# A change to a kernel

A Trainium2 kernel in Tile. Each change is traced through the code before it is run; then its result is given, and at the end why.

## The inputs

From the reference program:

~~~python
D_MODEL = 1024
BATCH = 1
SEQ = 1024
DEPTH = 2
N_AB_LAYERS = (DEPTH + 1) // 2
N_C_LAYERS = DEPTH // 2
RG_WIDTH = D_MODEL
RG_BLOCKS = 8
RG_BLOCK_DIM = RG_WIDTH // RG_BLOCKS
RG_CONV = 4
RG_C = 8.0
HG_WIDTH = D_MODEL
HG_HEAD_DIM = 128
HG_HEADS = HG_WIDTH // HG_HEAD_DIM
HG_CHUNK = 64
AB_IN_WIDTH = 2 * RG_WIDTH + 4 * HG_WIDTH
AB_MIX_WIDTH = RG_WIDTH + HG_WIDTH
AB_SPLITS = [RG_WIDTH, 2 * RG_WIDTH, 2 * RG_WIDTH + HG_WIDTH,
             2 * RG_WIDTH + 2 * HG_WIDTH, 2 * RG_WIDTH + 3 * HG_WIDTH]
RW_WIDTH = 2 * D_MODEL
RW_HEAD_DIM = 64
RW_HEADS = RW_WIDTH // RW_HEAD_DIM
RW_LORA = 64
RMS_EPS = 1e-6
GN_EPS = 64e-5
kernel_name = "hybrid_rglru_hgrn2_rwkv7_trunk"
_first_inputs = setup_inputs
_narrow_inputs = setup_inputs
~~~

The reference program's inputs, by name, type and shape:

~~~text
x: float32 [1, 1024, 1024]
ab_norm_g: float32 [1, 1024]
ab_w_in: float32 [1, 1024, 6144]
rg_conv_w: float32 [1, 4, 1024]
rg_conv_b: float32 [1, 1024]
rg_w_a: float32 [1, 8, 128, 128]
rg_b_a: float32 [1, 1024]
rg_w_x: float32 [1, 8, 128, 128]
rg_b_x: float32 [1, 1024]
rg_lambda: float32 [1, 1024]
hg_lb_logits: float32 [2, 1024]
hg_norm_g: float32 [1, 128]
ab_w_out: float32 [1, 2048, 1024]
c_norm_g: float32 [1, 1024]
c_mu: float32 [1, 6, 1024]
c_w_r: float32 [1, 1024, 2048]
c_w_k: float32 [1, 1024, 2048]
c_w_v: float32 [1, 1024, 2048]
c_w_g: float32 [1, 1024, 2048]
c_w0: float32 [1, 2048]
c_w1: float32 [1, 1024, 64]
c_w2: float32 [1, 64, 2048]
c_a0: float32 [1, 2048]
c_a1: float32 [1, 1024, 64]
c_a2: float32 [1, 64, 2048]
c_k_k: float32 [1, 2048]
c_k_a: float32 [1, 2048]
c_r_k: float32 [1, 32, 64]
c_lnx_g: float32 [1, 2048]
c_lnx_b: float32 [1, 2048]
c_w_o: float32 [1, 2048, 1024]
final_g: float32 [1024]
~~~

## The kernel

This version passes the check below. Parts that the changes do not touch are left out, as marked.

~~~python
import math
from contextlib import ExitStack
import concourse.bass as bass
import concourse.tile as tile
from concourse import mybir
from concourse.masks import make_identity
from concourse._compat import with_exitstack
F32 = mybir.dt.float32
F32R = mybir.dt.float32r
U32 = mybir.dt.uint32
AF = mybir.ActivationFunctionType
ALU = mybir.AluOpType
AX = mybir.AxisListType
PSUM = bass.MemoryType.PSUM
DRAM = bass.MemoryType.DRAM
P = 128
T = 1024
D = 1024
TH = 512
NK = D // P
NCH = TH // 64
NPAIR = 16
KAPPA = math.exp(-0.5)
@with_exitstack
def trunk_kernel(ctx: ExitStack, tc: tile.TileContext, I, out, dbg=None):
    nc = tc.nc
    V, S, G, PE = nc.vector, nc.scalar, nc.gpsimd, nc.tensor
    mult, add, sub = ALU.mult, ALU.add, ALU.subtract
    cp = ctx.enter_context(tc.tile_pool(name="cp", bufs=1))
    wp = ctx.enter_context(tc.tile_pool(name="wp", bufs=3))
    bigs = ExitStack()
    big = [bigs.enter_context(tc.tile_pool(name="big", bufs=16))]
    pp = [bigs.enter_context(tc.tile_pool(name="pp", bufs=1, space=PSUM))]
    nb_ = [dict(g=3, m=2, q=2, e=1)]
    dp = ctx.enter_context(tc.tile_pool(name="dp", bufs=1, space=DRAM))
    def bank(tag):
        return lambda name: pp[0].tile([P, 512], F32, tag=tag, bufs=nb_[0][tag], name=name)
    pg, pm, pe_, pq_, pb_, ps_, ph_, py_ = (bank(t) for t in "gmeqbshy")
    def after(later, earlier):
        tc.add_manual_dep(later.ins, earlier.ins.name,
                          mybir.DependencyInfo(mybir.DependencyClass.NoSync, mybir.DependencyReason.DATA),
                          reason="order of activation tables")
    setup = ExitStack()
    tp = setup.enter_context(tc.tile_pool(name="tp", bufs=1))
    ident = cp.tile([P, P], F32, name="ident")
    make_identity(nc, ident)
    onesr = cp.tile([P, P], F32R, name="onesr")
    bd = cp.tile([P, P], F32, name="bd")
    triu = cp.tile([P, P], F32, name="triu")
    rwm = cp.tile([P, P], F32, name="rwm")
    cols = cp.tile([P, 4], F32, name="cols")
# ... lines 52 to 55 left out
    sm64 = cp.tile([P, TH], F32, name="sm64")
# ... lines 57 to 60 left out
    strict = tp.tile([P, P], F32, name="strict")
    G.affine_select(out=strict, in_=triu, compare_op=ALU.is_ge, fill=0.0, base=-1,
                    pattern=[[1, P]], channel_multiplier=-1)
    G.affine_select(out=triu, in_=triu, compare_op=ALU.is_ge, fill=0.0, base=0,
                    pattern=[[1, P]], channel_multiplier=-1)
# ... lines 66 to 68 left out
    tmpc = tp.tile([P, P], F32, name="tmpc")
# ... lines 70 to 73 left out
    cent = cp.tile([P, P], F32, name="cent")
    V.scalar_tensor_tensor(cent, tmpc, -1.0 / 64, ident, op0=mult, op1=add)
    blk = tp.tile([P, P], F32, name="blk")
    G.memset(blk, 1.0)
    bd16 = cp.tile([P, P], F32, name="bd16")
    bd3 = blk.rearrange("p (b t) -> p b t", t=16)
    G.affine_select(out=bd16.rearrange("p (b t) -> p b t", t=16), in_=bd3, compare_op=ALU.is_ge, fill=0.0,
                    base=0, pattern=[[-16, 8], [0, 16]], channel_multiplier=1)
    G.affine_select(out=bd16.rearrange("p (b t) -> p b t", t=16), in_=bd16.rearrange("p (b t) -> p b t", t=16),
                    compare_op=ALU.is_ge, fill=0.0, base=15, pattern=[[16, 8], [0, 16]], channel_multiplier=-1)
    bmz2 = cp.tile([P, P], F32, name="bmz2")
# ... lines 85 to 94 left out
    for gi, grp in enumerate(groups):
        n = sum(r for _, r in grp)
        rows = tp.tile([P, P], F32, name=f"rows{gi}")
# ... lines 98 to 111 left out
        pt = cp.tile([P, P], F32, name=f"prm{gi}")
# ... lines 113 to 119 left out
    small = cp.tile([P, 12, 8], F32, name="small")
    e_, y_, y2, hh, sp8, spn8, q0, q1, lb, omlb, q2, q3 = (small[:, i, :] for i in range(12))
    S.activation(e_, lam, AF.Abs)
    S.activation(e_, e_, AF.Exp, scale=-1.0)
    V.tensor_scalar(y_, e_, 2.0, None, op0=add)
    V.reciprocal(y_, y_)
    V.tensor_tensor(y_, y_, e_, op=mult)
    V.tensor_tensor(y2, y_, y_, op=mult)
    V.tensor_scalar(hh, y2, 1.0 / 17, 1.0 / 15, op0=mult, op1=add)
    for c in (13, 11, 9, 7, 5, 3, 1):
        V.tensor_tensor(hh, hh, y2, op=mult)
        V.tensor_scalar(hh, hh, 1.0 / c, None, op0=add)
    V.tensor_tensor(hh, hh, y_, op=mult)
    V.tensor_scalar(q0, lam, -1.0, 0.0, op0=mult, op1=ALU.max)
    V.scalar_tensor_tensor(q0, hh, 2.0, q0, op0=mult, op1=add)
    V.tensor_scalar(sp8, q0, 8.0, None, op0=mult)
# ... lines 136 to 142 left out
    V.tensor_tensor(q3, q3, q2, op=add)
    V.reciprocal(q3, q3)
    V.tensor_tensor(lb, q2, q3, op=mult)
    V.tensor_scalar(omlb, lb, -1.0, 1.0, op0=mult, op1=add)
    eye = cp.tile([64, 16, 16], F32, name="eye")
# ... lines 148 to 150 left out
    bm64 = cp.tile([P, 64], F32, name="bm64")
    V.tensor_tensor(bm64, bd16[:, 0:64], bd16[:, 64:128], op=add)
    bmz = cp.tile([P, 32], F32, name="bmz")
# ... lines 154 to 156 left out
    kam1 = cp.tile([P, 16], F32, name="kam1")
    V.tensor_scalar(kam1, prm["c_k_a"], -1.0, 1.0, op0=mult, op1=add)
    y0d = dp.tile([16, P, T], F32, name="y0d")
    h1d = dp.tile([T, D], F32, name="h1d")
    u1d = dp.tile([2, P, NK, TH], F32, name="u1d")
    rd = dp.tile([2, NPAIR, P, TH], F32, name="rd")
    gd = dp.tile([2, NPAIR, P, TH], F32, name="gd")
    vd = dp.tile([2, NPAIR, P, TH], F32, name="vd")
    y1d = dp.tile([16, P, T], F32, name="y1d")
    cd = dp.tile([2, NPAIR, P, TH], F32, name="cd")
    ad = dp.tile([2, NPAIR, P, TH], F32, name="ad")
    def load_w(src, k, c, name):
        k2 = k // 2
        v = src.rearrange("(k p) c -> p k c", p=P)
        hs, ls = [], []
        for q in range(2):
            ks = slice(q * k2, (q + 1) * k2)
            st = wp.tile([P, k2, c], F32, tag="wst", bufs=2, name=f"wst_{name}")
            nc.sync.dma_start(st, v[:, ks])
            h, l = wsplit(st, k2, c, name)
            hs += [h[:, i] for i in range(k2)]
            ls += [l[:, i] for i in range(k2)]
        return hs, ls
    def wsplit(st, k2, c, name):
        h = wp.tile([P, k2, c], F32R, tag="wH", bufs=3, name=f"wH_{name}")
        l = wp.tile([P, k2, c], F32R, tag="wL", bufs=3, name=f"wL_{name}")
        S.copy(h, st)
        V.tensor_tensor(l, st, h.bitcast(F32), op=sub)
        return h, l
    def xtiles(name):
        return ([big[0].tile([P, TH], F32R, tag="xH", name=f"{name}H{k}") for k in range(NK)],
                [big[0].tile([P, TH], F32R, tag="xL", name=f"{name}L{k}") for k in range(NK)])
    def gemm(ps, w, xh, xl):
        h, l = w
        for k in range(NK):
            PE.matmul(ps, h[k], xh[k], start=(k == 0), stop=False)
            PE.matmul(ps, h[k], xl[k], start=False, stop=False)
            PE.matmul(ps, l[k], xh[k], start=False, stop=(k == NK - 1))
    def rms_rstd(pool, ss, n, width, name):
        v = pool.tile([P, n], F32, tag="rs_v", bufs=2, name=f"rsv_{name}")
        r = pool.tile([P, n], F32, tag="rs_r", bufs=2, name=f"rsr_{name}")
        t = pool.tile([P, n], F32, tag="rs_t", bufs=2, name=f"rst_{name}")
        V.tensor_scalar(v, ss, 1.0 / width, 1e-6, op0=mult, op1=add)
        S.activation(r, v, AF.Sqrt)
        V.reciprocal(r, r)
        V.tensor_tensor(t, r, r, op=mult)
        V.tensor_tensor(t, t, v, op=mult)
        V.tensor_scalar(t, t, -0.5, 1.5, op0=mult, op1=add)
        V.tensor_tensor(r, r, t, op=mult)
        return r
    def split(pool, x, shape, tag, name, bufs=2):
        h = pool.tile(shape, F32R, tag=tag + "h", bufs=bufs, name=f"{name}_h")
        l = pool.tile(shape, F32R, tag=tag + "l", bufs=bufs, name=f"{name}_l")
        S.copy(h, x)
        G.tensor_tensor(l, x, h.bitcast(F32), op=sub)
        return h, l
    def out_proj(hf, yd, W, finish):
# ... lines 214 to 218 left out
        for q in range(16):
            st = wp.tile([P, TH], F32, tag="wst", bufs=2, name="yst")
# ... lines 221 to 240 left out
    with tc.tile_pool(name="pre", bufs=1) as pre:
        for hf in range(2):
            ss = pre.tile([P, 4], F32, tag="ss", bufs=2, name=f"ss{hf}")
            xts = []
            for tb in range(4):
                xt = pre.tile([P, D], F32, tag="xt", bufs=6, name=f"xt{tb}")
                r0 = hf * TH + tb * P
                (nc.sync if tb % 2 else nc.scalar).dma_start(xt, x2[r0:r0 + P, :])
                jk = pre.tile([P, D], F32, tag="jk", bufs=2, name="jk")
# ... lines 250 to 266 left out
    w0 = l0.enter_context(tc.tile_pool(name="w0", bufs=1))
    def W0(tag, name=None, bufs=1, shape=(P, TH), dtype=F32):
        return w0.tile(list(shape), dtype, tag=tag, bufs=bufs, name=name or tag)
# ... lines 270 to 276 left out
    hg_state = {}
    def wblock(c0, name):
        return load_w(Win[:, c0:c0 + P], NK, P, name)
    def rg_block(n):
        wxa = wblock(n * P, "xa")
        wa = W0("wa", bufs=2, shape=(P, P))
# ... lines 283 to 305 left out
        for hf in range(2):
# ... lines 307 to 334 left out
            nc.sync.dma_start(y0d[n, :, hf * TH:(hf + 1) * TH], y)
    def hg_block(n):
        lbc, omc = lb[:, n:n + 1], omlb[:, n:n + 1]
        wf = wblock(3072 + n * P, "f")
# ... lines 339 to 384 left out
        for hf in range(2):
# ... lines 386 to 397 left out
            V.copy_predicated(sc.rearrange("p (b t) -> p b t", t=P),
                              triu.bitcast(U32).unsqueeze(1).broadcast_to([P, 4, P]),
                              psc.rearrange("p (b t) -> p b t", t=P))
            pkv = pq_("pkv")
            for b in range(4):
                bs = slice(b * P, (b + 1) * P)
                PE.matmul(pkv[:, bs], kt[:, bs], vt[:, bs], start=True, stop=True)
            po = pe_("po")
            for b in range(4):
                bs = slice(b * P, (b + 1) * P)
                first = hf == 0 and b == 0
                sm = None
# ... lines 410 to 413 left out
                if not first:
                    PE.matmul(po[:, bs], sm, qd[:, bs], start=False, stop=True)
                nst = W0("st", bufs=3, shape=(P, P))
                if first:
# ... lines 418 to 430 left out
            pvr = pm("pvr")
            PE.matmul(pvr, onesr, sqh, start=True, stop=False)
            PE.matmul(pvr, onesr, sql, start=False, stop=True)
            S.activation(sq, pvr, AF.Ln, scale=1.0 / P, bias=eps6)
            S.activation(sq, sq, AF.Exp, scale=-0.5)
            V.tensor_tensor(sq, po, sq, op=mult)
            y = W0("y", bufs=2)
            G.tensor_tensor(y, sq, sg, op=mult)
            nc.sync.dma_start(y0d[8 + n, :, hf * TH:(hf + 1) * TH], y)
    for n in range(8):
        rg_block(n)
        hg_block(n)
    l0.close()
    with tc.tile_pool(name="e0", bufs=1) as e0:
        for hf in range(2):
            ht = e0.tile([P, 4, D], F32, tag="ht", bufs=1, name=f"ht{hf}")
            for tb in range(4):
                r0 = hf * TH + tb * P
                nc.scalar.dma_start(ht[:, tb, :], x2[r0:r0 + P, :])
            def fin0(tb, cs, acc):
                V.tensor_tensor(ht[:, tb, cs], acc, ht[:, tb, cs], op=add)
            out_proj(hf, y0d, I["ab_w_out"][0], fin0)
            ss = e0.tile([P, 4], F32, tag="ss", bufs=2, name=f"ss1{hf}")
            for tb in range(4):
                r0 = hf * TH + tb * P
                nc.sync.dma_start(h1d[r0:r0 + P, :], ht[:, tb, :])
                jk = e0.tile([P, D], F32, tag="jk", bufs=2, name="jk")
                S.activation(jk, ht[:, tb, :], AF.Square, accum_out=ss[:, tb:tb + 1])
            rstd = rms_rstd(e0, ss, 4, D, f"h{hf}")
            hs = []
            for tb in range(4):
                hh_ = e0.tile([P, D], F32, tag="hs", bufs=4, name=f"hs{tb}")
                V.tensor_scalar(hh_, ht[:, tb, :], rstd[:, tb:tb + 1], None, op0=mult)
                hs.append(hh_)
            for k in range(NK):
                ps = pm("hT")
                for tb in range(4):
                    PE.transpose(ps[:, tb * P:(tb + 1) * P], hs[tb][:, k * P:(k + 1) * P], ident)
                uk = e0.tile([P, TH], F32, tag="uk", bufs=3, name="uk")
                S.activation(uk, ps, AF.Copy, scale=prm["c_norm_g"][:, k:k + 1])
                nc.sync.dma_start(u1d[hf, :, k, :], uk)
    if dbg is not None and "h1" in dbg:
        nc.sync.dma_start(dbg["h1"], h1d)
        return
    hr = (slice(0, 64), slice(64, 128))
    ur = (slice(64, 128), slice(0, 64))
    sper = cp.tile([P, NPAIR, 64], F32, name="sper")
    lor = []
    def shifted(pool, hf, k, tu="u", td="dl"):
        u = pool.tile([P, TH + 1], F32, tag=tu, bufs=2 if tu == "u" else 1, name="u")
        nc.sync.dma_start(u[:, 1:], u1d[hf, :, k, :])
        if hf == 0:
            G.memset(u[:, 0:1], 0.0)
        else:
            nc.sync.dma_start(u[:, 0:1], u1d[0, :, k, TH - 1:TH])
        dl = pool.tile([P, TH], F32, tag=td, bufs=1, name="dl")
        G.tensor_tensor(dl, u[:, 0:TH], u[:, 1:TH + 1], op=sub)
        return u[:, 1:TH + 1], dl
    def mix(x, u, dl, i, k, xh, xl):
        V.scalar_tensor_tensor(x, dl, prm["c_mu"][:, i * 8 + k:i * 8 + k + 1], u, op0=mult, op1=add)
        S.copy(xh, x)
        G.tensor_tensor(xl, x, xh.bitcast(F32), op=sub)
    with tc.tile_pool(name="gr", bufs=1) as gr:
        ws = []
        for w1 in ("c_w1", "c_a1"):
            hs, ls = [], []
            v = I[w1][0].rearrange("(k p) c -> p k c", p=P)
            for q in range(2):
                st = wp.tile([P, 4, P], F32, tag="wst", bufs=2, name="l1st")
                for d in range(2):
                    nc.sync.dma_start(st[:, :, d * 64:(d + 1) * 64], v[:, q * 4:q * 4 + 4])
                h = gr.tile([P, 4, P], F32R, name=f"{w1}h{q}")
                l = gr.tile([P, 4, P], F32R, name=f"{w1}l{q}")
                S.copy(h, st)
                V.tensor_tensor(l, st, h.bitcast(F32), op=sub)
                hs += [h[:, i] for i in range(4)]
                ls += [l[:, i] for i in range(4)]
            ws.append((hs, ls))
        for hf in range(2):
            pss = [pm("lora"), pm("lora")]
            for k in range(NK):
                u, dl = shifted(gr, hf, k)
                for j, i in ((0, 1), (1, 4)):
                    xh = gr.tile([P, TH], F32R, tag="lxh", bufs=2, name="lxh")
                    xl = gr.tile([P, TH], F32R, tag="lxl", bufs=2, name="lxl")
                    mix(gr.tile([P, TH], F32, tag="xm", bufs=2, name="xm"), u, dl, i, k, xh, xl)
                    h, l = ws[j]
                    PE.matmul(pss[j], h[k], xh, start=(k == 0), stop=False)
                    PE.matmul(pss[j], h[k], xl, start=False, stop=False)
                    PE.matmul(pss[j], l[k], xh, start=False, stop=(k == NK - 1))
            fl = gr.tile([P, TH], F32R, name=f"lorl{hf}")
            fs = []
            for j, act in ((0, AF.Tanh), (1, AF.Copy)):
                f = gr.tile([P, TH], F32, tag="lf", bufs=2, name="lf")
                S.activation(f, pss[j], act)
                fh = gr.tile([P, TH], F32R, name=f"lorh{hf}{j}")
                S.copy(fh, f)
                V.tensor_tensor(fl[hr[j]], f[hr[j]], fh[hr[j]].bitcast(F32), op=sub)
                fs.append(fh)
            lor.append((fs, fl))
        for j, W in ((0, I["c_w2"][0]), (1, I["c_a2"][0])):
            for q in range(4):
                st = wp.tile([P, 512], F32, tag="wst", bufs=2, name="l2st")
                for d in range(2):
                    nc.sync.dma_start(st[d * 64:(d + 1) * 64, :], W[:, q * 512:(q + 1) * 512])
                hl = wp.tile([P, 512], F32R, tag="wH", bufs=3, name="l2hl")
                S.copy(hl, st)
                h2 = wp.tile([P, 512], F32R, tag="wL", bufs=3, name="l2h")
                V.tensor_copy(h2[0:64], hl[0:64].bitcast(F32))
                V.tensor_tensor(h2[64:128], st[64:128], hl[64:128].bitcast(F32), op=sub)
                for pq in range(4):
                    p = q * 4 + pq
                    cs = slice(pq * P, (pq + 1) * P)
                    for hf in range(2):
                        ps = pg("lora2")
                        PE.matmul(ps, h2[:, cs], lor[hf][0][j], start=True, stop=False)
                        PE.matmul(ps, hl[hr[j], cs], lor[hf][1][hr[j]], start=False, stop=True)
                        o = gr.tile([P, TH], F32, tag="gro", bufs=3, name="gro")
                        S.activation(o, ps, AF.Sigmoid, bias=prm["c_w0" if j == 0 else "c_a0"][:, p:p + 1])
                        if j == 0:
                            o2 = gr.tile([P, TH], F32, tag="cum", bufs=2, name="cum")
# ... lines 552 to 555 left out
        for i, nm, W in ((5, "g", I["c_w_g"][0]), (0, "r", I["c_w_r"][0]), (3, "v", I["c_w_v"][0])):
            xs = []
            for hf in range(2):
                xh, xl = xtiles(nm)
                for k in range(NK):
                    u, dl = shifted(gr, hf, k)
                    x = gr.tile([P, TH], F32, tag="xm", bufs=2, name="xm")
                    mix(x, u, dl, i, k, xh[k], xl[k])
                xs.append((xh, xl))
            for p in range(NPAIR):
                w = load_w(W[:, p * P:(p + 1) * P], NK, P, nm)
                for hf in range(2):
                    ps = pg("gr")
                    gemm(ps, w, *xs[hf])
                    o = gr.tile([P, TH], F32, tag="gro", bufs=3, name="gro")
# ... lines 571 to 574 left out
                    else:
                        S.copy(o, ps)
                        nc.scalar.dma_start((rd if nm == "r" else vd)[hf, p], o)
    identr = cp.tile([P, P], F32R, name="identr")
    V.tensor_copy(identr, ident)
    id2r = cp.tile([P, 64], F32R, name="id2r")
    for h in range(2):
        V.tensor_copy(id2r[hr[h]], ident[hr[h], hr[h]])
    bigs.close()
    u1 = ctx.enter_context(ExitStack())
    big[0] = u1.enter_context(tc.tile_pool(name="big1", bufs=8))
    pp[0] = u1.enter_context(tc.tile_pool(name="pp1", bufs=1, space=PSUM))
    nb_[0] = dict(g=1, e=1, m=2, b=1, s=1, h=1, y=1)
    w1p = u1.enter_context(tc.tile_pool(name="w1", bufs=1))
    def W1(tag, bufs=1, shape=(P, TH), dtype=F32, name=None):
        return w1p.tile(list(shape), dtype, tag=tag, bufs=bufs, name=name or tag)
    def ch(t, w=64):
        return t.rearrange("p (c t) -> p c t", t=w)
    xkv = {}
    def stage_x(hf):
        xk = xtiles("xk")
        for k in range(NK):
            u, dl = shifted(w1p, hf, k, "lam", "sqa")
            mix(W1("ysq", name="xm"), u, dl, 2, k, xk[0][k], xk[1][k])
        xkv[hf] = xk
    tabs = S.preload_act_table_set("natural_log_exp_and_others")
    after(tabs, lact)
    def stage_g(u):
        hf, p = u["hf"], u["p"]
        cs = slice(p * P, (p + 1) * P)
        wk = load_w(I["c_w_k"][0][:, cs], NK, P, "k")
        pk = pg("pk")
        gemm(pk, wk, *xkv[hf])
        u["kr"] = W1("kr", bufs=3)
        S.copy(u["kr"], pk)
    def halves(tag, bufs, shape):
        return [W1(tag, bufs=bufs, shape=shape) for _ in range(2)]
    def stage_a(u):
        hf, p = u["hf"], u["p"]
        pv1 = slice(p, p + 1)
        kr = u["kr"]
        vb = W1("vb")
        nc.scalar.dma_start(vb, vd[hf, p])
        rt = W1("r")
        nc.scalar.dma_start(rt, rd[hf, p])
        cum = W1("cum")
        nc.scalar.dma_start(cum, cd[hf, p])
        a = W1("a")
        nc.scalar.dma_start(a, ad[hf, p])
        lamt = W1("lam", shape=(P, NCH, 65))
        G.memset(lamt[:, :, 0:1], 1.0)
        after(S.activation(lamt[:, :, 1:65], ch(cum), AF.Exp, scale=-KAPPA), tabs)
        lc = W1("lc", bufs=4, shape=(P, NCH))
        G.tensor_scalar(lc, lamt[:, :, 64], 1.0, None, op0=mult)
        li = cum
        S.activation(li, cum, AF.Exp, scale=KAPPA)
        k = W1("k", bufs=2)
        S.activation(k, a, AF.Identity, scale=prm["c_k_a"][:, pv1], bias=kam1[:, pv1])
        V.tensor_tensor(k, kr, k, op=mult)
        sq = W1("sqa")
        S.activation(sq, kr, AF.Square, scale=prm["c_k_k"][:, pv1])
        pn = pe_("pn")
        PE.matmul(pn, bd, sq, start=True, stop=True)
        V.tensor_scalar(sq, pn, 1e-24, None, op0=ALU.max)
        S.activation(sq, sq, AF.Ln)
        S.activation(sq, sq, AF.Exp, scale=-0.5)
        kk = kr
        V.scalar_tensor_tensor(kk, kr, prm["c_k_k"][:, pv1], sq, op0=mult, op1=mult)
        pt = W1("P", bufs=3, shape=(P, NCH, P))
        bk = W1("BK", bufs=2, shape=(P, NCH, P))
        V.scalar_tensor_tensor(pt[:, :, 0:64], ch(kk), -1.0, lamt[:, :, 0:64], op0=mult, op1=mult)
        V.tensor_tensor(pt[:, :, 64:128], ch(rt), lamt[:, :, 1:65], op=mult)
        G.tensor_tensor(kk, kk, a, op=mult)
        for h in range(2):
            G.tensor_tensor(bk[hr[h], :, h * 64:h * 64 + 64], ch(k)[hr[h]], ch(li)[hr[h]], op=mult)
            V.tensor_tensor(bk[hr[h], :, 64 - h * 64:128 - h * 64], ch(kk)[hr[h]], ch(li)[hr[h]], op=mult)
        V.scalar_tensor_tensor(rt, rt, prm["c_r_k"][:, pv1], k, op0=mult, op1=mult)
        pb = pe_("pb")
        PE.matmul(pb, bd, rt, start=True, stop=True)
        bv = W1("bv", bufs=4)
        V.tensor_tensor(bv, pb, vb, op=mult)
        am = halves("am", 6, (P, 2, 4, P))
        nd = dp.tile([NCH * 2 * 4160], F32, tag="nd", bufs=2, name="nd")
        ndw = nd.rearrange("(c h x) -> c h x", h=2, x=4160)
        for q in range(2):
            for h in range(2):
                pa = pm("pa")
                for c in range(4):
                    PE.matmul(pa[:, c * P:(c + 1) * P], bk[hr[h], q * 4 + c, :], pt[hr[h], q * 4 + c, :],
                              start=True, stop=True)
                V.tensor_tensor(am[q][:, h], pa.rearrange("p (c t) -> p c t", t=P),
                                rwm.unsqueeze(1).broadcast_to([P, 4, P]), op=mult)
                nc.sync.dma_start(
                    ndw[q * 4:q * 4 + 4, 1 - h, 0:4096].rearrange("c (m t) -> m c t", t=64), am[q][ur[h], h, :, 0:64])
        nb = W1("nb", shape=(64, 16, 16))
        nc.sync.dma_start(nb, nd.rearrange("(p x) -> p x", x=1040)[:, 0:1024].rearrange(
            "p (m s) -> p m s", s=64)[:, :, 0:16])
        pat = pm("pat")
        for c in range(NCH):
            for h in range(2):
                PE.matmul(pat[ur[h], c * 64:(c + 1) * 64], pt[hr[h], c, 0:64], ident[hr[h], hr[h]],
                          start=True, stop=True, tile_position=(hr[h].start, ur[h].start))
        atm = W1("atm", bufs=3, shape=(P, NCH, 64))
        S.copy(atm.rearrange("p c k -> p (c k)"), pat)
        bkt = W1("bkt", bufs=3, shape=(P, 2, NCH, 64))
        for h in range(2):
            pbt = pm("pbt")
            for c in range(NCH):
                PE.transpose(pbt[:, c * 64:(c + 1) * 64], bk[hr[h], c, :], ident[hr[h], hr[h]])
            S.copy(bkt[:, h].rearrange("p c d -> p (c d)"), pbt)
        u.update(pt=pt, am=am, bkt=bkt, atm=atm, bv=bv, nb=nb, lc=lc)
    def stage_b(u):
        am, nb = u["am"], u["nb"]
        vT = W1("vT")
        nc.scalar.dma_start(vT, vd[u["hf"], u["p"]])
        uv = halves("uv", 4, (P, 2, 4, 64))
        pvt = pb_("pvt")
        for c in range(NCH):
            for h in range(2):
                PE.matmul(pvt[hr[h], c * 64:(c + 1) * 64], vT[hr[h], c * 64:(c + 1) * 64], cent[hr[h], hr[h]],
                          start=True, stop=True, tile_position=(h * 64, h * 64))
        for q in range(2):
            for h in range(2):
                S.copy(uv[q][hr[h], h], pvt[hr[h], q * 256:(q + 1) * 256].rearrange("p (c v) -> p c v", v=64))
        pr0 = pb_("pr0")
        for c in range(NCH):
            for h in range(2):
                PE.matmul(pr0[ur[h], c * 64:(c + 1) * 64], am[c // 4][hr[h], h, c % 4, 0:64],
                          uv[c // 4][hr[h], h, c % 4, :], start=True, stop=True,
                          tile_position=(hr[h].start, ur[h].start))
        rs = W1("rs", bufs=2, shape=(P, NCH, 64))
        S.copy(rs.rearrange("p c v -> p (c v)"), pr0)
        xd = dp.tile([NCH, P, 16], F32, tag="xd", bufs=2, name="xd")
        xi = W1("xi", bufs=2, shape=(64, 16, 16))
        G.tensor_scalar(xi, eye, 1.0, None, op0=mult)
        tmp = W1("itmp", shape=(64, 64))
        for m in range(0, 15):
            w = 15 - m
            n = m + 1
            t3 = tmp[:, 0:n * w].rearrange("p (i t) -> p i t", t=w)
            V.tensor_tensor(t3, xi[:, 0:n, m:m + 1].broadcast_to([64, n, w]),
                            nb[:, m:m + 1, m + 1:16].broadcast_to([64, n, w]), op=mult)
            V.tensor_tensor(xi[:, 0:n, m + 1:16], xi[:, 0:n, m + 1:16], t3, op=add)
        nc.sync.dma_start(xd.rearrange("c (k i) t -> (c k) i t", i=16), xi)
        yq = W1("yq", shape=(P, NCH, 2, 16))
        for d in range(2):
            nc.sync.dma_start(yq[:, :, d], xd.rearrange("c r t -> r c t"))
        xt = W1("xt", bufs=2, shape=(P, NCH, 64))
        G.tensor_tensor(xt.rearrange("p c (a x) -> p c a x", a=2),
                        yq.rearrange("p c d t -> p c (d t)").unsqueeze(2).broadcast_to([P, NCH, 2, 32]),
                        bm64.rearrange("p (a x) -> p a x", a=2).unsqueeze(1).broadcast_to([P, NCH, 2, 32]), op=mult)
        yt = W1("yt", shape=(P, NCH, 32))
        V.transpose(yt.rearrange("p c t -> p (c t)"), yq.rearrange("p c d t -> p (c d t)"))
        quads = [(h, b, slice(ur[h].start + b * 32, ur[h].start + b * 32 + 32)) for h in range(2) for b in range(2)]
        px = pb_("px")
        for c in range(NCH):
            for h, b, rq in quads:
                r16 = slice(rq.start, rq.start + 16)
                PE.matmul(px[rq, c * 32:c * 32 + 32], am[c // 4][r16, h, c % 4, b * 32:b * 32 + 32], yt[r16, c, :],
                          start=True, stop=True, tile_position=(rq.start, rq.start))
        x1 = W1("x1", shape=(P, NCH, 32))
        V.tensor_tensor(x1, px[:, 0:256].rearrange("p (c t) -> p c t", t=32),
                        bmz.unsqueeze(1).broadcast_to([P, NCH, 32]), op=mult)
        px2 = pb_("px2")
        for c in range(NCH):
            for h, b, rq in quads:
                PE.matmul(px2[rq, c * 64:c * 64 + 64], x1[rq, c, :], xt[rq, c, :], start=True, stop=True,
                          tile_position=(rq.start, rq.start))
        V.tensor_tensor(xt.rearrange("p c t -> p (c t)"), px2, xt.rearrange("p c t -> p (c t)"), op=add)
        x1 = W1("x1", shape=(P, NCH, 32))
        for h in range(2):
            r0 = ur[h].start
            V.transpose(x1[r0:r0 + 32].rearrange("p c t -> p (c t)"), xt[r0:r0 + 32, :, 0:32])
        pl = pb_("pl")
        for c in range(NCH):
            for h in range(2):
                r0 = ur[h].start
                ra, rb = slice(r0, r0 + 32), slice(r0 + 32, r0 + 64)
                PE.matmul(pl[rb, c * 32:c * 32 + 32], am[c // 4][ra, h, c % 4, 32:64], x1[ra, c, :],
                          start=True, stop=True, tile_position=(r0, r0 + 32))
        for h in range(2):
            rb = slice(ur[h].start + 32, ur[h].start + 64)
            S.copy(x1[rb].rearrange("p c t -> p (c t)"), pl[rb, 0:256])
        pl2 = pb_("pl2")
        for c in range(NCH):
            for h in range(2):
                r0 = ur[h].start
                ra, rb = slice(r0, r0 + 32), slice(r0 + 32, r0 + 64)
                PE.matmul(pl2[ra, c * 32:c * 32 + 32], x1[rb, c, :], xt[rb, c, 32:64], start=True, stop=True,
                          tile_position=(r0 + 32, r0))
        for h in range(2):
            ra = slice(ur[h].start, ur[h].start + 32)
            S.copy(xt[ra, :, 32:64], pl2[ra, 0:256].rearrange("p (c t) -> p c t", t=32))
        u.update(xt=xt, uv=uv, rs=rs)
    def stage_s(u):
        hf, p = u["hf"], u["p"]
        xt, lc, pt, am, bkt, atm, uv, rs = (u[n_] for n_ in ("xt", "lc", "pt", "am", "bkt", "atm", "uv", "rs"))
        def cs(c):
            return slice(c * 64, c * 64 + 64)
        p1 = ps_("p1")
        for c in range(NCH):
            for h in range(2):
                PE.matmul(p1[ur[h], cs(c)], xt[ur[h], c, :], atm[ur[h], c, :], start=True, stop=True,
                          tile_position=(ur[h].start, ur[h].start))
        t1 = W1("t1", shape=(P, NCH, 64))
        S.copy(t1.rearrange("p c k -> p (c k)"), p1)
        p0 = ps_("p0")
        for c in range(NCH):
            for h in range(2):
                PE.matmul(p0[ur[h], cs(c)], xt[ur[h], c, :], rs[ur[h], c, :], start=True, stop=True,
                          tile_position=(ur[h].start, ur[h].start))
        for q in range(2):
            V.tensor_copy(uv[q][ur[0], 0], p0[ur[0], q * 256:(q + 1) * 256].rearrange("p (c v) -> p c v", v=64))
            S.copy(uv[q][ur[1], 1], p0[ur[1], q * 256:(q + 1) * 256].rearrange("p (c v) -> p c v", v=64))
        p2 = ps_("p2")
        mi = PE.matmul(p2, identr, id2r.unsqueeze(1).broadcast_to([P, NCH, 64]), start=True, stop=False,
                       skip_group_check=True)
        for c in range(NCH):
            for h in range(2):
                m_ = PE.matmul(p2[hr[h], cs(c)], t1[ur[h], c, :], bkt[ur[h], h, c, :], start=False, stop=True,
                               tile_position=(ur[h].start, hr[h].start), skip_group_check=True)
                after(m_, mi)
        gm = W1("gm", shape=(P, NCH, 64))
        S.copy(gm.rearrange("p c k -> p (c k)"), p2)
        p3 = ps_("p3")
        for c in range(NCH):
            for h in range(2):
                PE.matmul(p3[hr[h], cs(c)], t1[ur[h], c, :], am[c // 4][ur[h], h, c % 4, 64:128], start=True,
                          stop=True, tile_position=(ur[h].start, hr[h].start))
        rp = W1("rp", shape=(P, NCH, 64))
        V.tensor_tensor(rp, p3.rearrange("p (c t) -> p c t", t=64), pt[:, :, 64:128], op=add)
        ph = ph_("ph")
        f = [None, None]
        for c in range(NCH):
            for h in range(2):
                m_ = PE.matmul(ph[hr[h], cs(c)], bkt[:, h, c, :], uv[c // 4][:, h, c % 4, :], start=(c == 0),
                               stop=False, skip_group_check=True)
                if c == 0:
                    f[h] = m_
                else:
                    after(m_, f[h])
        sts = W1("sts", bufs=2, shape=(P, NCH, 64))
        st = None if hf == 0 else sper[:, p, :]
        sl = []
        for c in range(NCH):
# ... lines 820 to 823 left out
            if st is not None:
                for h in range(2):
                    PE.matmul(ph[hr[h], cs(c)], gm[hr[h], c, :], st[hr[h], :], start=False, stop=True,
                              tile_position=(hr[h].start, hr[h].start), skip_group_check=True)
            nst = sper[:, p, :] if last else sts[:, c, :]
            V.tensor_scalar(nst, ph[:, cs(c)], lc[:, c:c + 1], None, op0=mult)
            st = nst
        py = py_("py")
        f = [None, None]
        for c in range(NCH):
            for h in range(2):
                m_ = PE.matmul(py[hr[h], cs(c)], uv[c // 4][:, h, c % 4, :], am[c // 4][:, h, c % 4, 64:128],
                               start=(c == 0), stop=False, skip_group_check=True)
                if c == 0:
                    f[h] = m_
                else:
                    after(m_, f[h])
        for c in range(NCH):
            if sl[c] is not None:
                for h in range(2):
                    PE.matmul(py[hr[h], cs(c)], sl[c][hr[h], :], rp[hr[h], c, :], start=False, stop=True,
                              tile_position=(hr[h].start, hr[h].start), skip_group_check=True)
        ysb = W1("ysb", bufs=2)
        S.copy(ysb, py)
        u["py"] = ysb
    def stage_n(u):
        hf, p = u["hf"], u["p"]
        pv1 = slice(p, p + 1)
        ysb = u["py"]
        gt = W1("gt")
        nc.scalar.dma_start(gt, gd[hf, p])
# ... lines 855 to 857 left out
        PE.matmul(pvr, bd, ysq, start=True, stop=True)
        S.activation(ysq, pvr, AF.Ln, scale=1.0 / 64, bias=epsgn)
        S.activation(ysq, ysq, AF.Exp, scale=-0.5)
        V.tensor_tensor(ysq, ysb, ysq, op=mult)
        V.scalar_tensor_tensor(ysq, ysq, prm["c_lnx_g"][:, pv1], u["bv"], op0=mult, op1=add)
        V.scalar_tensor_tensor(gt, ysq, prm["c_lnx_b"][:, pv1], gt, op0=add, op1=mult)
        nc.sync.dma_start(y1d[p, :, hf * TH:(hf + 1) * TH], gt)
    units = [dict(hf=hf, p=p) for hf in range(2) for p in range(NPAIR)]
    n = len(units)
# ... lines 867 to 880 left out
    big[0] = ctx.enter_context(tc.tile_pool(name="big2", bufs=16))
    pp[0] = ctx.enter_context(tc.tile_pool(name="pp2", bufs=1, space=PSUM))
    nb_[0] = dict(g=4)
    with tc.tile_pool(name="fp", bufs=1) as fp:
        fgb = fp.tile([P, D], F32, name="fgb")
        nc.sync.dma_start(fgb, I["final_g"].rearrange("(o d) -> o d", o=1).broadcast_to([P, D]))
        for hf in range(2):
            ht = fp.tile([P, 4, D], F32, tag="hf", bufs=2, name="hf")
            nc.scalar.dma_start(ht, h1d[hf * TH:(hf + 1) * TH, :].rearrange("(b p) d -> p b d", p=P))
            def fin1(tb, c_, acc):
                V.tensor_tensor(ht[:, tb, c_], acc, ht[:, tb, c_], op=add)
            out_proj(hf, y1d, I["c_w_o"][0], fin1)
            ss = fp.tile([P, 4], F32, tag="ssf", bufs=2, name="ssf")
            for tb in range(4):
                jk = fp.tile([P, D], F32, tag="jk", bufs=2, name="jkf")
                S.activation(jk, ht[:, tb, :], AF.Square, accum_out=ss[:, tb:tb + 1])
            rstd = rms_rstd(fp, ss, 4, D, f"f{hf}")
            for tb in range(4):
                V.scalar_tensor_tensor(ht[:, tb, :], ht[:, tb, :], rstd[:, tb:tb + 1], fgb, op0=mult, op1=mult)
                r0 = hf * TH + tb * P
                nc.sync.dma_start(out[0, r0:r0 + P, :], ht[:, tb, :])
_INS = ["x", "ab_norm_g", "ab_w_in", "rg_conv_w", "rg_conv_b", "rg_w_a", "rg_b_a", "rg_w_x", "rg_b_x",
        "rg_lambda", "hg_lb_logits", "hg_norm_g", "ab_w_out", "c_norm_g", "c_mu", "c_w_r", "c_w_k", "c_w_v",
        "c_w_g", "c_w0", "c_w1", "c_w2", "c_a0", "c_a1", "c_a2", "c_k_k", "c_k_a", "c_r_k", "c_lnx_g",
        "c_lnx_b", "c_w_o", "final_g"]
_OUTS = [((1, 1024, 1024), "float32")]
def kernel(**inputs):
# ... lines 908 to 911 left out
    from concourse.bass_utils import run_bass_kernel_spmd as _run
    nc = _bacc.Bacc("TRN2", target_bir_lowering=False, num_devices=1)
    arrays, args = {}, {}
    for name in _INS:
        a = _np.ascontiguousarray(inputs[name])
        arrays[f"in_{name}_dram"] = a
        args[name] = nc.dram_tensor(f"in_{name}_dram", a.shape, _mybir.dt.from_np(a.dtype), kind="ExternalInput").ap()
    shape, dtype = _OUTS[0]
    o = nc.dram_tensor("out_0_dram", shape, _mybir.dt.from_np(_np.dtype(dtype)), kind="ExternalOutput").ap()
    with _tile.TileContext(nc, schedule_with_timeline_sim=True) as tc:
        trunk_kernel(tc, args, o)
    r = _run(nc, [arrays], core_ids=[0])
    return r.results[0]["out_0_dram"]
~~~

## The check

Each version is built for the chip and then run in the instruction-level simulator with its race detector on. The run must end, and the outputs must be finite and agree with the reference within bounds. A version can fail by a data race, a semaphore race, a deadlock, NaN or inf, wrong values, a read of memory that it has not written, or a refusal by the build. The simulator fills memory that was never written with NaN and refuses most reads of bytes that still belong to an earlier tile. Tile gives a tile its slot at its first write; tiles of one tag take their slots in the order in which the code first writes them, while other ready work may be reordered; a deadlock over slots is found when the kernel is built.

## Change 1, to the kernel above

~~~diff
--- before.py
+++ after.py
@@ -590,6 +590,8 @@
         return w1p.tile(list(shape), dtype, tag=tag, bufs=bufs, name=name or tag)
     def ch(t, w=64):
         return t.rearrange("p (c t) -> p c t", t=w)
+    def eo(t):
+        return t.rearrange("p (g e t) -> p g e t", e=2, t=64)
     xkv = {}
     def stage_x(hf):
         xk = xtiles("xk")
@@ -640,14 +642,16 @@
         S.activation(sq, sq, AF.Exp, scale=-0.5)
         kk = kr
         V.scalar_tensor_tensor(kk, kr, prm["c_k_k"][:, pv1], sq, op0=mult, op1=mult)
-        pt = W1("P", bufs=3, shape=(P, NCH, P))
+        pt = W1("P", bufs=3, shape=(P, 16, 64))
         bk = W1("BK", bufs=2, shape=(P, NCH, P))
-        V.scalar_tensor_tensor(pt[:, :, 0:64], ch(kk), -1.0, lamt[:, :, 0:64], op0=mult, op1=mult)
-        V.tensor_tensor(pt[:, :, 64:128], ch(rt), lamt[:, :, 1:65], op=mult)
+        lam2 = lamt.rearrange("p (g e) t -> p g e t", e=2)
+        for e in range(2):
+            V.scalar_tensor_tensor(pt[:, 1 - e:8:2], eo(kk)[:, :, e], -1.0, lam2[:, :, e, 0:64], op0=mult, op1=mult)
+        V.tensor_tensor(pt[:, 8:16], ch(rt), lamt[:, :, 1:65], op=mult)
         G.tensor_tensor(kk, kk, a, op=mult)
-        for h in range(2):
-            G.tensor_tensor(bk[hr[h], :, h * 64:h * 64 + 64], ch(k)[hr[h]], ch(li)[hr[h]], op=mult)
-            V.tensor_tensor(bk[hr[h], :, 64 - h * 64:128 - h * 64], ch(kk)[hr[h]], ch(li)[hr[h]], op=mult)
+        bk4 = bk.rearrange("p (g e) (j t) -> p g (e j) t", e=2, j=2)
+        G.tensor_tensor(bk4[:, :, 0:4:3], eo(k), eo(li), op=mult)
+        V.tensor_tensor(bk4[:, :, 1:3], eo(kk), eo(li), op=mult)
         V.scalar_tensor_tensor(rt, rt, prm["c_r_k"][:, pv1], k, op0=mult, op1=mult)
         pb = pe_("pb")
         PE.matmul(pb, bd, rt, start=True, stop=True)
@@ -655,54 +659,55 @@
         V.tensor_tensor(bv, pb, vb, op=mult)
         am = halves("am", 6, (P, 2, 4, P))
         nd = dp.tile([NCH * 2 * 4160], F32, tag="nd", bufs=2, name="nd")
-        ndw = nd.rearrange("(c h x) -> c h x", h=2, x=4160)
+        ndw = nd.rearrange("(g h e x) -> g h e x", h=2, e=2, x=4160)
         for q in range(2):
             for h in range(2):
                 pa = pm("pa")
                 for c in range(4):
-                    PE.matmul(pa[:, c * P:(c + 1) * P], bk[hr[h], q * 4 + c, :], pt[hr[h], q * 4 + c, :],
-                              start=True, stop=True)
+                    i = q * 4 + c
+                    PE.matmul(pa[:, c * P:(c + 1) * P], bk[hr[h], i, :],
+                              pt[hr[h], i ^ 1:i + 9:8 + i - (i ^ 1)], start=True, stop=True)
                 V.tensor_tensor(am[q][:, h], pa.rearrange("p (c t) -> p c t", t=P),
                                 rwm.unsqueeze(1).broadcast_to([P, 4, P]), op=mult)
-                nc.sync.dma_start(
-                    ndw[q * 4:q * 4 + 4, 1 - h, 0:4096].rearrange("c (m t) -> m c t", t=64), am[q][ur[h], h, :, 0:64])
+                for e in range(2):
+                    nc.sync.dma_start(
+                        ndw[q * 2:q * 2 + 2, h, 1 - e, 0:4096].rearrange("g (m t) -> m g t", t=64),
+                        am[q][ur[e], h, e::2, 0:64])
         nb = W1("nb", shape=(64, 16, 16))
         nc.sync.dma_start(nb, nd.rearrange("(p x) -> p x", x=1040)[:, 0:1024].rearrange(
             "p (m s) -> p m s", s=64)[:, :, 0:16])
         pat = pm("pat")
-        for c in range(NCH):
-            for h in range(2):
-                PE.matmul(pat[ur[h], c * 64:(c + 1) * 64], pt[hr[h], c, 0:64], ident[hr[h], hr[h]],
-                          start=True, stop=True, tile_position=(hr[h].start, ur[h].start))
-        atm = W1("atm", bufs=3, shape=(P, NCH, 64))
+        for g in range(4):
+            PE.transpose(pat[:, g * P:(g + 1) * P], pt[:, 2 * g:2 * g + 2].rearrange("p c t -> p (c t)"), ident)
+        atm = W1("atm", bufs=3, shape=(P, 8, 64))
         S.copy(atm.rearrange("p c k -> p (c k)"), pat)
-        bkt = W1("bkt", bufs=3, shape=(P, 2, NCH, 64))
-        for h in range(2):
+        bkt = W1("bkt", bufs=3, shape=(P, 2, 8, 64))
+        for e in range(2):
             pbt = pm("pbt")
-            for c in range(NCH):
-                PE.transpose(pbt[:, c * 64:(c + 1) * 64], bk[hr[h], c, :], ident[hr[h], hr[h]])
-            S.copy(bkt[:, h].rearrange("p c d -> p (c d)"), pbt)
+            for g in range(4):
+                PE.transpose(pbt[:, g * P:(g + 1) * P], bk[:, 2 * g + e, :], ident)
+            S.copy(bkt[:, e].rearrange("p c d -> p (c d)"), pbt)
         u.update(pt=pt, am=am, bkt=bkt, atm=atm, bv=bv, nb=nb, lc=lc)
+    def cs(c):
+        return slice(c * 64, c * 64 + 64)
     def stage_b(u):
         am, nb = u["am"], u["nb"]
         vT = W1("vT")
         nc.scalar.dma_start(vT, vd[u["hf"], u["p"]])
         uv = halves("uv", 4, (P, 2, 4, 64))
         pvt = pb_("pvt")
-        for c in range(NCH):
-            for h in range(2):
-                PE.matmul(pvt[hr[h], c * 64:(c + 1) * 64], vT[hr[h], c * 64:(c + 1) * 64], cent[hr[h], hr[h]],
-                          start=True, stop=True, tile_position=(h * 64, h * 64))
+        for g in range(4):
+            PE.matmul(pvt[:, g * P:(g + 1) * P], vT[:, g * P:(g + 1) * P], cent, start=True, stop=True)
         for q in range(2):
-            for h in range(2):
-                S.copy(uv[q][hr[h], h], pvt[hr[h], q * 256:(q + 1) * 256].rearrange("p (c v) -> p c v", v=64))
+            for e in range(2):
+                S.copy(uv[q][hr[e], e], pvt[hr[e], q * 256:(q + 1) * 256].rearrange("p (c v) -> p c v", v=64))
         pr0 = pb_("pr0")
-        for c in range(NCH):
-            for h in range(2):
-                PE.matmul(pr0[ur[h], c * 64:(c + 1) * 64], am[c // 4][hr[h], h, c % 4, 0:64],
-                          uv[c // 4][hr[h], h, c % 4, :], start=True, stop=True,
-                          tile_position=(hr[h].start, ur[h].start))
-        rs = W1("rs", bufs=2, shape=(P, NCH, 64))
+        for j in range(8):
+            for e in range(2):
+                c = (j // 2) * 2 + e
+                PE.matmul(pr0[ur[e], cs(j)], am[c // 4][hr[e], j % 2, c % 4, 0:64], uv[j // 4][hr[e], e, j % 4, :],
+                          start=True, stop=True, tile_position=(hr[e].start, ur[e].start))
+        rs = W1("rs", bufs=2, shape=(P, 8, 64))
         S.copy(rs.rearrange("p c v -> p (c v)"), pr0)
         xd = dp.tile([NCH, P, 16], F32, tag="xd", bufs=2, name="xd")
         xi = W1("xi", bufs=2, shape=(64, 16, 16))
@@ -725,19 +730,20 @@
                         bm64.rearrange("p (a x) -> p a x", a=2).unsqueeze(1).broadcast_to([P, NCH, 2, 32]), op=mult)
         yt = W1("yt", shape=(P, NCH, 32))
         V.transpose(yt.rearrange("p c t -> p (c t)"), yq.rearrange("p c d t -> p (c d t)"))
-        quads = [(h, b, slice(ur[h].start + b * 32, ur[h].start + b * 32 + 32)) for h in range(2) for b in range(2)]
+        quads = [(e, b, slice(ur[e].start + b * 32, ur[e].start + b * 32 + 32)) for e in range(2) for b in range(2)]
         px = pb_("px")
         for c in range(NCH):
-            for h, b, rq in quads:
+            for e, b, rq in quads:
                 r16 = slice(rq.start, rq.start + 16)
-                PE.matmul(px[rq, c * 32:c * 32 + 32], am[c // 4][r16, h, c % 4, b * 32:b * 32 + 32], yt[r16, c, :],
+                ce = (c // 2) * 2 + e
+                PE.matmul(px[rq, c * 32:c * 32 + 32], am[ce // 4][r16, c % 2, ce % 4, b * 32:b * 32 + 32], yt[r16, c, :],
                           start=True, stop=True, tile_position=(rq.start, rq.start))
         x1 = W1("x1", shape=(P, NCH, 32))
         V.tensor_tensor(x1, px[:, 0:256].rearrange("p (c t) -> p c t", t=32),
                         bmz.unsqueeze(1).broadcast_to([P, NCH, 32]), op=mult)
         px2 = pb_("px2")
         for c in range(NCH):
-            for h, b, rq in quads:
+            for e, b, rq in quads:
                 PE.matmul(px2[rq, c * 64:c * 64 + 64], x1[rq, c, :], xt[rq, c, :], start=True, stop=True,
                           tile_position=(rq.start, rq.start))
         V.tensor_tensor(xt.rearrange("p c t -> p (c t)"), px2, xt.rearrange("p c t -> p (c t)"), op=add)
@@ -750,7 +756,8 @@
             for h in range(2):
                 r0 = ur[h].start
                 ra, rb = slice(r0, r0 + 32), slice(r0 + 32, r0 + 64)
-                PE.matmul(pl[rb, c * 32:c * 32 + 32], am[c // 4][ra, h, c % 4, 32:64], x1[ra, c, :],
+                ce = (c // 2) * 2 + h
+                PE.matmul(pl[rb, c * 32:c * 32 + 32], am[ce // 4][ra, c % 2, ce % 4, 32:64], x1[ra, c, :],
                           start=True, stop=True, tile_position=(r0, r0 + 32))
         for h in range(2):
             rb = slice(ur[h].start + 32, ur[h].start + 64)
@@ -769,45 +776,47 @@
     def stage_s(u):
         hf, p = u["hf"], u["p"]
         xt, lc, pt, am, bkt, atm, uv, rs = (u[n_] for n_ in ("xt", "lc", "pt", "am", "bkt", "atm", "uv", "rs"))
-        def cs(c):
-            return slice(c * 64, c * 64 + 64)
         p1 = ps_("p1")
-        for c in range(NCH):
-            for h in range(2):
-                PE.matmul(p1[ur[h], cs(c)], xt[ur[h], c, :], atm[ur[h], c, :], start=True, stop=True,
-                          tile_position=(ur[h].start, ur[h].start))
-        t1 = W1("t1", shape=(P, NCH, 64))
+        for j in range(8):
+            for e in range(2):
+                PE.matmul(p1[ur[e], cs(j)], xt[ur[e], j, :], atm[ur[e], j, :], start=True, stop=True,
+                          tile_position=(ur[e].start, ur[e].start))
+        t1 = W1("t1", shape=(P, 8, 64))
         S.copy(t1.rearrange("p c k -> p (c k)"), p1)
         p0 = ps_("p0")
-        for c in range(NCH):
-            for h in range(2):
-                PE.matmul(p0[ur[h], cs(c)], xt[ur[h], c, :], rs[ur[h], c, :], start=True, stop=True,
-                          tile_position=(ur[h].start, ur[h].start))
+        for j in range(8):
+            for e in range(2):
+                PE.matmul(p0[ur[e], cs(j)], xt[ur[e], j, :], rs[ur[e], j, :], start=True, stop=True,
+                          tile_position=(ur[e].start, ur[e].start))
         for q in range(2):
             V.tensor_copy(uv[q][ur[0], 0], p0[ur[0], q * 256:(q + 1) * 256].rearrange("p (c v) -> p c v", v=64))
             S.copy(uv[q][ur[1], 1], p0[ur[1], q * 256:(q + 1) * 256].rearrange("p (c v) -> p c v", v=64))
         p2 = ps_("p2")
         mi = PE.matmul(p2, identr, id2r.unsqueeze(1).broadcast_to([P, NCH, 64]), start=True, stop=False,
                        skip_group_check=True)
-        for c in range(NCH):
-            for h in range(2):
-                m_ = PE.matmul(p2[hr[h], cs(c)], t1[ur[h], c, :], bkt[ur[h], h, c, :], start=False, stop=True,
-                               tile_position=(ur[h].start, hr[h].start), skip_group_check=True)
+        for j in range(8):
+            for e in range(2):
+                c, h = (j // 2) * 2 + e, (j + e) % 2
+                jj = (j // 2) * 2 + h
+                m_ = PE.matmul(p2[hr[h], cs(c)], t1[ur[e], jj, :], bkt[ur[e], e, jj, :], start=False, stop=True,
+                               tile_position=(ur[e].start, hr[h].start), skip_group_check=True)
                 after(m_, mi)
         gm = W1("gm", shape=(P, NCH, 64))
         S.copy(gm.rearrange("p c k -> p (c k)"), p2)
         p3 = ps_("p3")
-        for c in range(NCH):
-            for h in range(2):
-                PE.matmul(p3[hr[h], cs(c)], t1[ur[h], c, :], am[c // 4][ur[h], h, c % 4, 64:128], start=True,
-                          stop=True, tile_position=(ur[h].start, hr[h].start))
+        for j in range(8):
+            for e in range(2):
+                c, h = (j // 2) * 2 + e, (j + e) % 2
+                PE.matmul(p3[hr[h], cs(c)], t1[ur[e], (j // 2) * 2 + h, :], am[c // 4][ur[e], h, c % 4, 64:128], start=True,
+                          stop=True, tile_position=(ur[e].start, hr[h].start))
         rp = W1("rp", shape=(P, NCH, 64))
-        V.tensor_tensor(rp, p3.rearrange("p (c t) -> p c t", t=64), pt[:, :, 64:128], op=add)
+        V.tensor_tensor(rp, p3.rearrange("p (c t) -> p c t", t=64), pt[:, 8:16], op=add)
         ph = ph_("ph")
         f = [None, None]
         for c in range(NCH):
             for h in range(2):
-                m_ = PE.matmul(ph[hr[h], cs(c)], bkt[:, h, c, :], uv[c // 4][:, h, c % 4, :], start=(c == 0),
+                j = (c // 2) * 2 + h
+                m_ = PE.matmul(ph[hr[h], cs(c)], bkt[:, c % 2, j, :], uv[c // 4][:, c % 2, j % 4, :], start=(c == 0),
                                stop=False, skip_group_check=True)
                 if c == 0:
                     f[h] = m_
@@ -832,7 +841,8 @@
         f = [None, None]
         for c in range(NCH):
             for h in range(2):
-                m_ = PE.matmul(py[hr[h], cs(c)], uv[c // 4][:, h, c % 4, :], am[c // 4][:, h, c % 4, 64:128],
+                j = (c // 2) * 2 + h
+                m_ = PE.matmul(py[hr[h], cs(c)], uv[c // 4][:, c % 2, j % 4, :], am[c // 4][:, h, c % 4, 64:128],
                                start=(c == 0), stop=False, skip_group_check=True)
                 if c == 0:
                     f[h] = m_
~~~

### Trace

1. The hunks in order.
- `eo`: a view of a [P,512] tile as g=4, e=2, t=64, so chunk c = 2g+e.
- `pt` becomes (P,16,64) at the same 4096 bytes; `kk` goes to slots 0..7, `rt` to 8..15. `bk` is written over all partitions through `bk4`.
- `ndw` is reordered to (g h e x). The `pa` moving operand is a stepped slice, and each (q,h) has two DMAs.
- `pat` and `pbt` become 128-wide transposes; `cs` moves out one scope.
- `pvt` becomes four full matmuls against `cent`; `uv` and `pr0` are indexed by parity e.
- `px`, `pl` read `am` through `ce`.
- `p1`, `p0`, `p2`, `p3`, `ph`, `py`, `rp` are re-indexed.
No tag, `bufs` or tile size changes, since NCH = 8.

2. `pt`. `pt[:, 1 - e:8:2]` at e=0 gives slots 1,3,5,7 for chunks 0,2,4,6, and at e=1 slots 0,2,4,6 for chunks 1,3,5,7. Chunk c sits in slot c^1. The read `i ^ 1:i + 9:8 + i - (i ^ 1)` at i=0 is 1:9:7, giving {1,8}. At i=1 it is 0:10:9, giving {0,9}; at i=4, 5:13:7, {5,12}; at i=7, 6:16:9, {6,15}. Each is kk of chunk i, then r of chunk i, 128 columns, in bounds. `rp` reads `pt[:, 8:16]` in natural order.

3. `bk`. The index (e j) takes 0 and 3 for `k` (`0:4:3`) and 1 and 2 for `kk` (`1:3`). An even chunk holds [k | b], an odd chunk [b | k], for both heads. All four slots are written, and both outputs are in SBUF, so GpSimd is legal here. In `pa`, k rows land on hr[e] and b rows on ur[e], with e = c%2 = i%2. Is `rwm` blind to parity? Its lines are left out. The old code applied one `rwm` over 128 rows to both arrangements ([k|b] for h=0, [b|k] for h=1), so its two halves must already be alike.

4. `nd`. Element offset is 4160·(4g+2h+e'), 16 blocks, 66560 in total as before. The source `am[q][ur[e], h, e::2, 0:64]` takes chunks 4q+e and 4q+2+e into g = 2q, 2q+1 at e' = 1-e. All 16 blocks get written. `nb` row p = 4·block+k reads from 1040k, which is the diagonal 16-block at row 16k. Then `xd` slot = block//2 = 2g+h = j, and the rows are (e', k, i). For e=0, e'=1 gives partitions 64..127 = ur[0]; for e=1, partitions 0..63 = ur[1]. So `xt[ur[e], j]` belongs to chunk 2g+e, head h.

5. `pat`. The input columns are slot 2g (chunk 2g+1), then slot 2g+1 (chunk 2g). After the transpose, partitions 0..63 = ur[1] hold the odd chunk, and the columns are (h,k), so the `atm` slot is j = 2g+h. This matches `xt` in `p1`. The four writes fill 512 fp32 columns, one bank, with K=128. `pbt` transposes chunk 2g+e, so `bkt[:, e, 2g+h]` has k-times on hr[e] and b-times on ur[e].

6. `pvt`. The output partitions are now the columns of `vT` in block g: times of chunk 2g on hr[0], of 2g+1 on hr[1]. The columns are (h,v). This needs `cent` to vanish off its diagonal 64-blocks. `cent = tmpc·(-1/64) + ident`, and the lines that fill `tmpc` (70 to 73) are left out; the old code read only `cent[hr[h], hr[h]]`. This point stays open and is not used for the finding. `uv[q][hr[e], e, jj]` holds j = 4q+jj, and the ur halves come from `p0` in stage_s.

7. Values downstream. `pr0` at j=3, e=1: c=3, `am[0][hr[1], 1, 3]`, `uv[0][hr[1], 1, 3]`, so head 1, chunk 3 on both sides. `px` at c=5, e=0: ce=4, head 1, `am[1][.., 1, 0]`, consistent. In `ph`, c=6, h=1 gives j=7, `uv[1][:, 0, 3]`, and `uv[c // 4]` equals `uv[j // 4]` because c and j share g. `py` uses the same indices. The arithmetic is consistent throughout.

8. Row tiles in one bank. The Trainium skill, "PSUM — Partial Sum Buffer", states that writes from different row tiles must not reach the same bank together unless software synchronises them, and that two such writes into one bank × quadrant were measured to raise the collision error. Tile gives two TensorE instructions queue order only, and that does not cover different row tiles. The Trainium skill, "TensorE: Matmul & The Clock Gate", shows matmuls on different row groups starting about 4 ns apart and running together. The question is whether any new loop sends two row tiles to the same bank and quadrants.

9. The loops that keep the old pairing. `pr0` maps row tile hr[e] to output ur[e]; `p1` and `p0` map ur[e] to ur[e]; `px`, `px2`, `pl`, `pl2` keep their `tile_position`. Each output quadrant has a single row tile writing to it, so these are disjoint. `pa` uses one hr[h] per PSUM tile.

10. `p2`. Before the change, row ur[h] always wrote hr[h], a fixed pairing. Now h = (j+e)%2:
- j=0, e=0: c=0, h=0, `tile_position=(64, 0)`, partitions 0..63, columns 0..63.
- j=0, e=1: c=1, h=1, (0, 64), partitions 64..127, columns 64..127.
- j=1, e=0: c=0, h=1, (64, 64), partitions 64..127, columns 0..63.
- j=1, e=1: c=1, h=0, (0, 0), partitions 0..63.
- j=7, e=0 and 1: c=6, h=1, (64, 64); c=7, h=0, (0, 0).
The second and third matmuls are adjacent, come from row tiles 0 and 64, and write quadrants 2 and 3 of the one bank of `ps_("p2")`. The fourth, (0,0), and the fifth (j=2, e=0, (64,0)) do the same on quadrants 0 and 1.

11. Does a line order them? `after(m_, mi)` is a `NoSync` edge to `mi` only, with no semaphore and no edge between the `m_`. Their columns are disjoint, and whatever the columns, Tile gives the two queue order only. All inputs (`t1`, `bkt`) are complete before the first one, so no wait falls between them. The swizzle (j+e)%2 separates the two matmuls within one j but not across neighbouring j. `p3` has the same positions in its own tile, with no `after` edge at all. The written bits stay sound: `mi` sets them over all of `p2`, and `p3` uses `start=True` once per region.

12. Weighing. Indices, coverage and slots hold, with `tmpc` and `rwm` unseen. The stepped moving operand has whole 64-element runs within the row. The printed fault is the pair of unsynchronised TensorE writes from row tiles 0 and 64 into one bank and the same quadrants, met first in `p2` of the first stage_s and again in `p3`. It is present on any ordering, since each quadrant pair receives both row tiles. The forecast is a PSUM bank conflict, with wrong values from `cent` as a lesser possibility.

Verdict before the run: it fails with a data race (chance of passing: 20 in 100).

### Result

The version failed with a data race.

~~~text
PsumBankConflict: PSUM bank conflict (core 0): PE WRITE(p2_13192) and the earlier PE WRITE(p2_13192) both use PSUM bank 5, partitions 64-95, and nothing orders them: the earlier instruction is PE instruction #7345 and engine PE is only synchronized with PE instructions through #7325. PSUM collision: two Tensor Engine matmuls from different row tiles (stationary operands at SBUF partitions 0 and 64, tiling mode 64x64) write the same PSUM bank quadrant (partitions 64-127 and 64-127) without ordering. The PE array runs different row tiles of one tiling mode concurrently; on trn2 this is NRT error 1004 (PSUM_COLLISION) at 4 or more fp32 columns per matmul and silently wrong sums at 1-2 columns.
Prior Instruction I-13195 :  PE Matmult out=[dt.float32@p2_13192_set+32832:[[512, 64], [1, 64]]] in=[dt.float32@bkt_12782_set+576:[[1024, 64], [1, 64]], dt.float32@t1_13169_set+64:[[512, 64], [1, 64]]] start_tensor_calc=False stop_tensor_calc=True tile_size=(64, 64) tile_position=(0, 64) 
Current Instruction I-13196 :  PE Matmult out=[dt.float32@p2_13192_set+32768:[[512, 64], [1, 64]]] in=[dt.float32@bkt_12782_set+65600:[[1024, 64], [1, 64]], dt.float32@t1_13169_set+32832:[[512, 64], [1, 64]]] start_tensor_calc=False stop_tensor_calc=True tile_size=(64, 64) tile_position=(64, 64) 
~~~

## Trying a fix

Steps 10 and 11 found this: I-13195 at tile_position=(0, 64) and I-13196 at (64, 64) are the second and third matmuls of `p2`'s loop, colliding in bank 5, partitions 64-127. Each row tile needs its own PSUM tile; `p3` needs the same cure.

~~~diff
--- before.py
+++ after.py
@@ -792,9 +792,10 @@
             V.tensor_copy(uv[q][ur[0], 0], p0[ur[0], q * 256:(q + 1) * 256].rearrange("p (c v) -> p c v", v=64))
             S.copy(uv[q][ur[1], 1], p0[ur[1], q * 256:(q + 1) * 256].rearrange("p (c v) -> p c v", v=64))
-        p2 = ps_("p2")
-        mi = PE.matmul(p2, identr, id2r.unsqueeze(1).broadcast_to([P, NCH, 64]), start=True, stop=False,
-                       skip_group_check=True)
-        for j in range(8):
-            for e in range(2):
+        gm = W1("gm", shape=(P, NCH, 64))
+        for e in range(2):
+            p2 = ps_("p2")
+            mi = PE.matmul(p2, identr, id2r.unsqueeze(1).broadcast_to([P, NCH, 64]), start=True, stop=False,
+                           skip_group_check=True)
+            for j in range(8):
                 c, h = (j // 2) * 2 + e, (j + e) % 2
                 jj = (j // 2) * 2 + h
@@ -802,14 +803,13 @@
                                tile_position=(ur[e].start, hr[h].start), skip_group_check=True)
                 after(m_, mi)
-        gm = W1("gm", shape=(P, NCH, 64))
-        S.copy(gm.rearrange("p c k -> p (c k)"), p2)
-        p3 = ps_("p3")
-        for j in range(8):
-            for e in range(2):
+            S.copy(gm[:, e:8:2], p2.rearrange("p (c k) -> p c k", k=64)[:, e:8:2])
+        rp = W1("rp", shape=(P, NCH, 64))
+        for e in range(2):
+            p3 = ps_("p3")
+            for j in range(8):
                 c, h = (j // 2) * 2 + e, (j + e) % 2
                 PE.matmul(p3[hr[h], cs(c)], t1[ur[e], (j // 2) * 2 + h, :], am[c // 4][ur[e], h, c % 4, 64:128], start=True,
                           stop=True, tile_position=(ur[e].start, hr[h].start))
-        rp = W1("rp", shape=(P, NCH, 64))
-        V.tensor_tensor(rp, p3.rearrange("p (c t) -> p c t", t=64), pt[:, 8:16], op=add)
+            V.tensor_tensor(rp[:, e:8:2], p3.rearrange("p (c t) -> p c t", t=64)[:, e:8:2], pt[:, 8 + e:16:2], op=add)
         ph = ph_("ph")
         f = [None, None]
~~~

Each PSUM tile now gets tiled matmuls from `ur[e]` alone. Tag `s` has one slot, so the second parity waits for the first one's evacuation, which waits for its matmuls. The bank total stays 8, and the two stepped evacuations cover all 8 chunks while reading no unwritten column. The identity still precedes its additions. The main risk left is wrong values: if unseen `tmpc` is not block-diagonal, the full `cent` matmul mixes heads. Chance of passing: 83 in 100.

The patched version passed the check.

The run confirms both split loops and the values, including the full `cent` matmul; nothing ran on a chip, and no run tested the `p3` split alone. It cures the fault, giving up overlap of the two row tiles and computing the 512-column identity twice. "Each row tile needs its own PSUM tile" is too broad: `p1` and `p0` safely take both, in different quadrants. No other printed place needs mending.

## Why change 1 failed

The rule comes from the Trainium skill, "PSUM — Partial Sum Buffer": unsynchronised writes from different row tiles of one tiling mode into one bank × quadrant raise error 1004 at four or more fp32 columns. These matmuls write 64 columns, so a chip would raise that error too. Before the change, row tile `ur[h]` always wrote `hr[h]`, so the 64x64 matmuls reached each quadrant of `p2` from one row tile.

The trace in hindsight. Step 10 decided it, and it holds: it listed the colliding pair. Step 11 holds too: nothing orders the two.

The second fault, which step 11 named in `p3`, was not reached in the failing run. The patched version gives `p3` the same split, so its old form was never tested.

Step 3 rested on the left-out `rwm` lines, and step 6 left `cent` open because the `tmpc` lines are left out. The patched version keeps the `pa` masking and the full `pvt` matmul against `cent` unchanged and passes, which settles both doubts for the values in the simulator.

To carry over. When a change re-indexes matmuls that carry a `tile_position`, list the (row, column) position of every matmul into each PSUM tile, and check that no bank × quadrant is written by two row tiles of one tiling mode without a wait or an explicit drain between them. Disjoint columns, queue order and a `NoSync` edge do not separate such writes.
